# A change to a kernel

A Trainium2 kernel in raw Bass for eight cores. Each change is traced through the code before it is run; then its result is given, and at the end why.

## The inputs

From the reference program:

~~~python
D_MODEL = 2048
BATCH = 1
SEQ = 8192
DEPTH = 1
DEC_BATCH = 32
DEC_SEQ = 4
PAST_LEN = 16384
D_MIX = D_MODEL
D_ATTN = D_MIX // 2
D_CHUNK = D_MIX - D_ATTN
HEAD_DIM = 64
N_HEADS_A = D_ATTN // HEAD_DIM
CHUNK = 128
GROUP_WIDTH_B = 128
N_GROUPS_B = D_CHUNK // GROUP_WIDTH_B
DILATIONS = ((128, 1), (512, 4), (2048, 16))
MAX_WINDOW = 2048
BLOCK = 128
ROPE_THETA = 10000.0
EPS = 1e-6
NEG_INF = -1e30
SPLITS = (D_ATTN, 2 * D_ATTN, 3 * D_ATTN, 4 * D_ATTN, 4 * D_ATTN + D_CHUNK, 4 * D_ATTN + 2 * D_CHUNK)
D_IN = 4 * D_ATTN + 3 * D_CHUNK
def setup_inputs(seed: int = 0) -> dict:
    key = jax.random.key(seed)
    ks = jax.random.split(key, 14)
    wb = min(MAX_WINDOW, PAST_LEN)
    nrm = jax.random.normal
    f32 = jnp.float32
    return {
        'x_prompt': nrm(ks[0], (BATCH, SEQ, D_MODEL), f32),
        'x_sample': nrm(ks[1], (DEC_BATCH, DEC_SEQ, D_MODEL), f32),
        'cache_k': nrm(ks[2], (DEPTH, DEC_BATCH, wb, N_HEADS_A, HEAD_DIM), f32),
        'cache_v': nrm(ks[3], (DEPTH, DEC_BATCH, wb, N_HEADS_A, HEAD_DIM), f32),
        'norm_g': 1.0 + 0.02 * nrm(ks[4], (DEPTH, D_MODEL), f32),
        'w_in': nrm(ks[5], (DEPTH, D_MODEL, D_IN), f32) * D_MODEL ** -0.5,
        'ln_g': 1.0 + 0.02 * nrm(ks[6], (DEPTH, D_CHUNK), f32),
        'ln_b': 0.02 * nrm(ks[7], (DEPTH, D_CHUNK), f32),
        'w_s': nrm(ks[8], (DEPTH, N_GROUPS_B, CHUNK, CHUNK), f32) * CHUNK ** -0.5,
        'b_s': 1.0 + 0.02 * nrm(ks[9], (DEPTH, N_GROUPS_B, CHUNK), f32),
        'w_out': nrm(ks[10], (DEPTH, D_MIX, D_MODEL), f32) * D_MIX ** -0.5,
        'final_g': 1.0 + 0.02 * nrm(ks[11], (D_MODEL,), f32),
    }
~~~

## The kernel

This version passes the check below. Parts that the changes do not touch are left out, as marked.

~~~python
import numpy as np
from contextlib import ExitStack
import concourse.bass as bass
import concourse.mybir as mybir
from concourse.bass_utils import run_bass_kernel_spmd
F32, BF16 = mybir.dt.float32, mybir.dt.bfloat16
AF = mybir.ActivationFunctionType
ALU = mybir.AluOpType
AX = mybir.AxisListType
NCORES = 8
D = 2048
DIN = 7168
TOWN = 1024
THALO = 2048
EPS = 1e-6
SCALE = 0.125
C_Q, C_K, C_V, C_GA, C_U, C_VC, C_GB = 0, 1024, 2048, 3072, 4096, 5120, 6144
def sl(start, n, step):
    return slice(start, start + (n - 1) * step + 1, step)
class Arena:
    def __init__(self, ap, nwords):
        self.ap = ap
        self.n = nwords
        self.p = 0
    def f32(self, n):
        self.p = (self.p + 15) // 16 * 16
        a = self.ap[:, self.p:self.p + n]
        self.p += n
        assert self.p <= self.n, ("arena overflow", self.p, self.n)
        return a
    def bf(self, n):
        assert n % 2 == 0
        return self.f32(n // 2).bitcast(BF16)
def blk_rows(n):
    if n < 24:
        return 128, (n % 8) * 128
    return 16, 1024
PIECES = [C_K, C_K + 512, C_V, C_V + 512, C_VC, C_VC + 512, C_U, C_U + 512, C_Q, C_Q + 512]
SLOT = [1, 2, 0, 3, 1, 2, 0, 1, 2, 0]
SLOT_USE = [SLOT[:p].count(SLOT[p]) for p in range(10)]
PREV_PIECE = [max([q for q in range(p) if SLOT[q] == SLOT[p]], default=None) for p in range(10)]
CBLK = [24] + list(range(16, 24))
TSPLIT = ((0, 352), (352, 344), (696, 344))
def tile_list():
    def nat(n, p):
        return (p, n, blk_rows(n)[1], blk_rows(n)[0])
# ... lines 47 to 52 left out
    out += [nat(n, p) for n in CBLK for p in (4, 5)]
    out += [(p, cb, t0, nt) for p in (6, 7) for cb in range(4) for (t0, nt) in TSPLIT]
    out += [nat(n, p) for p in (8, 9) for n in range(16, 25)]
    return out
TILES = tile_list()
NT = len(TILES)
LAST_OF_P = [max(k for k, t in enumerate(TILES) if t[0] == p) for p in range(10)]
FIRST_OF_P = [min(k for k, t in enumerate(TILES) if t[0] == p) for p in range(10)]
ROPES = [k for k, t in enumerate(TILES) if t[0] in (0, 1, 8, 9)]
ROPE_OF = {k: r for r, k in enumerate(ROPES)}
NKR = sum(1 for k in ROPES if TILES[k][0] < 2)
KVT = [k for k, t in enumerate(TILES) if t[0] < 4]
VSCR = [k for k in KVT if TILES[k][0] >= 2 and TILES[k][1] < 24]
VSCR_OF = {k: i for i, k in enumerate(VSCR)}
OWN = [k for k in KVT if TILES[k][1] >= 16]
OWN_OF = {k: i for i, k in enumerate(OWN)}
OWNK = [k for k in OWN if TILES[k][0] < 2]
OWNV = [k for k in OWN if TILES[k][0] >= 2]
LAST_READ = {n: max(k for k in KVT if TILES[k][1] == n) for n in range(25)}
LAST_ROPE_OF_BLK = {n: max(ROPE_OF[k] for k in KVT if TILES[k][1] == n and TILES[k][0] < 2) for n in range(25)}
MULS = [k for k, t in enumerate(TILES) if t[0] in (6, 7)]
MUL_OF = {k: q for q, k in enumerate(MULS)}
FIRST_MID = next(k for k, t in enumerate(TILES) if t[1] == 8)
GCOLS = [('b', 0), ('b', 1)]
for _c in range(6):
    GCOLS += [('a', _c), ('b', _c + 2)]
GCOLS += [('a', 6), ('a', 7)]
GTILES = [(kind, c, t0, nt) for (kind, c) in GCOLS for (t0, nt) in TSPLIT]
NG = len(GTILES)
GPIECES = [(kind, 2 * q) for q in range(4) for kind in ('b', 'a')]
GPIECE_LAST = [max(g for g, t in enumerate(GTILES) if t[0] == kind and t[1] in (c, c + 1)) for (kind, c) in GPIECES]
def order_p():
    ev = [('W', 0), ('W', 1)]
    st = dict(x=0, s=0, t=0, fr=0)
    def build(n):
        while st['x'] <= min(n + 2, 24):
            ev.append(('X', st['x']))
            st['x'] += 1
            if st['x'] <= 2:
                ev.append(('S', st['s']))
                st['s'] += 1
        while st['s'] <= min(n + 1, 24):
            ev.append(('S', st['s']))
            st['s'] += 1
        ev.append(('T', n))
        st['t'] = n + 1
    roped = []
    muls = []
    for k, (p, b, t0, nt) in enumerate(TILES):
        if p < 4:
            while st['t'] <= (min(b + 1, 7) if k < FIRST_MID and p == 0 else b):
# ... lines 104 to 112 left out
        ev.append(('N', k))
        if roped and k - roped[0] >= 2:
            ev.append(('F', ROPE_OF[roped.pop(0)]))
        ev.append(('E', k))
        if k in ROPE_OF:
            roped.append(k)
        for q in range(4, 10):
            if k == LAST_OF_P[PREV_PIECE[q]] + 1:
# ... lines 121 to 129 left out
        if k == LAST_OF_P[3]:
            while roped:
                ev.append(('F', ROPE_OF[roped.pop(0)]))
            ev.append(('CI', 0))
        if p in (4, 5):
            pos = CBLK.index(b)
            if p == 4 and pos >= 1:
                ev.append(('R', pos - 1))
            if p == 5 and pos >= 3:
                ev.append(('M', pos - 3))
        if p == 6:
            i = k - FIRST_OF_P[6]
            if i == 0:
                ev.append(('R', 8))
            if i in (0, 1, 3):
                ev.append(('M', (6, 7, 0, 8)[i]))
        if k in MUL_OF:
            muls.append(k)
        if k >= FIRST_OF_P[6] + 4 and muls:
            ev.append(('D', muls.pop(0)))
            if len(muls) > 1:
                ev.append(('D', muls.pop(0)))
        if k == FIRST_OF_P[7]:
            ev.append(('TQ', 0))
    while roped:
        ev.append(('F', ROPE_OF[roped.pop(0)]))
    return ev
ORDERP = order_p()
def order_a():
    chunks = [(g, j) for g in range(NG - 3) for j in range(16)]
    ev, gpos, late, made = [], 0, [], 0
    ns, np_, su, gyu = 0, 0, [], {}
    for u in range(160):
        h, i = u // 20, u % 20
        if h < 7 and i == 10:
            ev.append(('QZ', h + 1))
        ev.append(('QK', u))
        if ns < 32 and u >= 4 + 4.65 * ns and ns - np_ < 2:
            ev.append(('SQ', ns))
            su.append(u)
            ns += 1
        if made < len(late) and late[made][0] <= u:
            ev.append(('GY', late[made][1]))
            gyu[late[made][1]] = u
            made += 1
        n = len(chunks) * (u + 1) // 160
        while gpos < n:
            g, j = chunks[gpos]
            m = min(n - gpos, 16 - j)
            ev.append(('G', g, j, j + m))
            gpos += m
            if j + m == 16:
                ev.append(('GE', g))
                late.append((u + 1, g))
        if u >= 2:
            ev.append(('PV', u - 2))
        if np_ < ns and u >= su[np_] + 3 and 2 <= gpos % 16 <= 13 and gyu.get(gpos // 16 - 1, u) < u:
            ev.append(('SP', np_, gpos // 16))
            np_ += 1
            if np_ % 2 == 0 and np_ // 2 + 1 < 16:
                ev.append(('CL', np_ // 2 + 1))
            if np_ == 32:
                ev.append(('WO', 8))
        if h >= 1 and i == 1:
            ev.append(('XC', h - 1))
        if h >= 1 and i in (2, 3, 4):
            ev.append(('FIN', h - 1, i - 2))
        if h >= 1 and i in (6, 7):
            ev.append(('FM', h - 1, i - 6))
        if late and made and u >= late[0][0] + (3 if GTILES[late[0][1]][0] == 'a' else 0):
            ev.append(('GM', late.pop(0)[1]))
            made -= 1
        if h >= 1 and i == 4:
            ev.append(('WO', h - 1))
        if gpos >= 16 * (GPIECE_LAST[5] + 1) and ('WO', 9) not in ev:
            ev.append(('WO', 9))
    ev += [('PV', 158), ('PV', 159), ('XC', 7)]
    ev += [('GY', g) for _, g in late[made:]]
    ev += [('GM', g) for _, g in late]
    for g in range(NG - 3, NG):
        ev += [('G', g, 0, 16), ('GE', g), ('GY', g)]
        if g == NG - 3:
            ev += [('FIN', 7, part) for part in range(3)] + [('FM', 7, e) for e in range(2)]
    ev += [('GM', g) for g in range(NG - 3, NG)]
    assert np_ == 32, np_
    order = [e[0] + str(e[1]) for e in ev if e[0] in ('GE', 'GY', 'GM')]
    assert all(order.index('GY%d' % g) < order.index('GE%d' % (g + 2)) for g in range(NG - 2))
    closed = {e[1]: n for n, e in enumerate(ev) if e[0] == 'FM'}
    assert all(closed[GTILES[e[1]][1]] < n for n, e in enumerate(ev) if e[0] == 'GM' and GTILES[e[1]][0] == 'a')
    assert all(order.index('GM%d' % g) < order.index('GY%d' % (g + 3)) for g in range(NG - 3))
    return ev
ORDERA = order_a()
SLOTS = [(e[0], e[1]) for e in ORDERA if e[0] in ('QK', 'SQ')]
SLOT_OF = {e: n for n, e in enumerate(SLOTS)}
SP_TILE = {e[1]: e[2] for e in ORDERA if e[0] == 'SP'}
SP_BEFORE = {g: max([it for it in SP_TILE if SP_TILE[it] < g], default=None) for g in range(NG)}
def build_program():
    nc = bass.Bass("TRN2", target_bir_lowering=False)
    def din(name, shape, dt=F32):
        return nc.dram_tensor(name, list(shape), dt, kind="ExternalInput").ap()
    def dout(name, shape, dt=F32):
        return nc.dram_tensor(name, list(shape), dt, kind="ExternalOutput").ap()
# ... lines 232 to 257 left out
    kscr = nc.dram_tensor("kscr", [4, 1024, 1024], BF16, kind="Internal").ap()
    vscr = nc.dram_tensor("vscr", [3072, 8 * 192], BF16, kind="Internal").ap()
    w_in_v = w_in.rearrange("(j p) c -> p j c", p=128)
    w_out_v = w_out.rearrange("(j p) c -> p j c", p=128)
    NW = 53200
    with ExitStack() as es:
        arena_t = es.enter_context(nc.sbuf_tensor("arena", [128, NW], F32))
        ps = es.enter_context(nc.psum_tensor("ps", [128, 4096], F32))
        psb = ps[:, :].bitcast(BF16)
        def sem(name):
            return es.enter_context(nc.semaphore(name))
        def sems(name, n):
            return [sem("%s%d" % (name, i)) for i in range(n)]
        A = Arena(arena_t, NW)
# ... lines 272 to 276 left out
        KT = A.bf(8 * 3072).rearrange("p (h t) -> p h t", h=8)
        xnT_mark = A.p
        xnT = A.bf(16 * 1040).rearrange("p (j t) -> p j t", j=16)
        aq_mark = A.p
        QTA = A.bf(8 * 1040).rearrange("p (h t) -> p h t", h=8)
        CT = A.bf(8 * 1040).rearrange("p (h t) -> p h t", h=8)
# ... lines 283 to 336 left out
        QZ = [A.bf(2 * 1024).rearrange("p (e t) -> p e t", e=2) for _ in range(2)]
# ... lines 338 to 342 left out
        WG = []
        for a in wg_marks:
            A.p = a
            WG.append(A.bf(16 * 256).rearrange("p (j c) -> p j c", j=16))
        KTq, Vc, WoK = [], [], []
        for a in (r_mark + 10240, r_mark + 2048):
# ... lines 349 to 363 left out
        def wo_rows(j):
            if 8 <= j < 15:
                return [KT[:, j - 8, 0:1024], KT[:, j - 8, 1024:2048]]
            if j == 15 or j < 2:
                a = {15: 0, 0: 2, 1: 4}[j]
                return [KT[:, a, 2048:3072], KT[:, a + 1, 2048:3072]]
            r = WoK[j - 2] if j < 6 else WoG[j - 6]
            return [r[:, 0:1024], r[:, 1024:2048]]
        XY = ps[:, 0:2048].rearrange("p (e t) -> p e t", e=2)
# ... lines 373 to 391 left out
        s_of = sems("own_out_landed", 3)
        s_ktr = sem("ktr_done")
        s_kt = sem("kt_done")
        s_v1 = sem("v_ones_set")
# ... lines 396 to 411 left out
        s_mix = sem("mix_full")
        s_mixd = sem("mix_done")
        s_tm = sem("chan_mul_done")
        s_tq = sem("tabq_in")
# ... lines 416 to 420 left out
        s_qzc = sem("qz_copied")
        s_g = sem("gate_full")
        s_gex = sem("gate_exp_step")
        s_gf = sem("gate_bank_free")
        s_gm = sem("gate_mul_done")
        s_wg = sems("wg_in", 3)
        s_sgs = sem("gate_samp_done")
        s_sgm = sem("gate_samp_mul_done")
# ... lines 429 to 457 left out
        def x_src(n):
            if n < 16:
                return x_halo[n * 128:(n + 1) * 128, :]
            return x_own[(n - 16) * 128:(n - 15) * 128, :] if n < 24 else x_samp[:, :]
        def own_src(b):
            return x_own[b * 128:(b + 1) * 128, :] if b < 8 else x_samp[:, :]
        def own_rows(b):
            return 128 if b < 8 else 16
        def nbank(k):
            return ps[:, (4 + k % 2) * 512:(5 + k % 2) * 512]
        def pst_of(n):
            return psb[:, (n % 2) * 2048:(n % 2 + 1) * 2048].rearrange("p (j t) -> p j t", j=16)
        def pk_of(r):
            s = r % 2
            return psb[:, (6 + s) * 1024:(6 + s) * 1024 + 512].rearrange("p (i t) -> p i t", i=4)
        def rope_bufs(r):
            s = r % 2
            return (raw[s], rt[s], rtmp[s], rob[s]) if r < NKR else (rawq[s], rtq[s], rtmpq[s], robq[s])
        def rope_tab(k):
            p, n, t0, nt = TILES[k]
            return tabs[n % 8] if p < 2 else tabq[:, n - 16, :]
        def rope_dst(k):
            p, n, t0, nt = TILES[k]
            h4 = 4 * (p % 2)
            if p >= 8:
                return QTA[:, h4:h4 + 4, t0:t0 + nt]
            if n == 24:
                return KTs[:, h4:h4 + 4, 0:16]
            lt = n * 128 if n < 16 else 2048 + t0
            return KT[:, h4:h4 + 4, lt:lt + 128]
        def mix_ps(pos):
            return ps[:, (pos % 2) * 1024:(pos % 2) * 1024 + 8 * own_rows((pos - 1) % 9)].rearrange("p (g t) -> p g t", g=8)
        def ps_slot(n):
            return ps[:, (4 + n % 2) * 512:(5 + n % 2) * 512]
        def ps_unit(u):
            return ps_slot(SLOT_OF['QK', u])
        def ps_sample(it):
            return ps_slot(SLOT_OF['SQ', it])[:, 0:72].rearrange("p (m q) -> p m q", m=9)
        def gbank(g):
            return ps[:, (6 + g % 2) * 512:(6 + g % 2) * 512 + GTILES[g][3]]
        def sample_out(it):
            c = (6 + (SP_TILE[it] + 1) % 2) * 512
            return ps[:, c:c + 8], ps[:, c + 8:c + 16]
        def gpiece(g):
            kind, c, t0, nt = GTILES[g]
            return GPIECES.index((kind, c // 2 * 2)), 128 * (c % 2)
        def unit_scores(u):
            i = u % 20
            if i < 4:
                return [(sl(4 * i + s, 128, 16), sl(4 * i + s, 64, 16), 128 * s, 64) for s in range(4)]
            if i == 4:
                return [(slice(1920, 2048), slice(0, 128), 0, 128), (slice(2944, 3072), slice(896, 1024), 256, 128)]
            if i < 12:
                m = i - 5
                return [(slice(2048 + 128 * m, 2176 + 128 * m), slice(128 * m, 128 * m + 256), 0, 256)]
            r = i % 4
            if i < 16:
                return [(sl(2048 + r, 128, 4), sl(r, 256, 4), 0, 256)]
            return [(sl(2560 + r, 128, 4), sl(512 + r, 128, 4), 0, 128), (sl(1536 + r, 128, 4), sl(r, 128, 4), 256, 128)]
        def unit_values(u, e):
            i = u % 20
# ... lines 519 to 530 left out
        def unit_mask(u):
            i = u % 20
            return mtab[:, 0 if i < 4 else 1 if i == 4 else 2 if i < 12 else 3 if i < 16 else 4, :]
        def tensor_program(E):
            E.wait_ge(s_const, 32)
            for ev in ORDERP:
                if ev[0] == 'T':
# ... lines 538 to 544 left out
                    for j in range(16):
                        ins = E.transpose(out=pst[:, j, 0:nt], in_=xn[n % 2][0:nt, j * 128:(j + 1) * 128], identity=ident[0:nt, 0:nt])
                    ins.then_inc(s_tr, 1)
                elif ev[0] == 'N':
                    k = ev[1]
                    p, b, t0, nt = TILES[k]
                    if p < 4:
                        E.wait_ge(s_xa, b + 1)
                        E.wait_ge(s_xb, b + 1)
                    E.wait_ge(s_win[SLOT[p]], 16 * (SLOT_USE[p] + 1))
                    if k >= 2:
                        E.wait_ge(s_natf, k - 1)
                    W = Wst[SLOT[p]]
                    for j in range(16):
                        if p in (6, 7):
                            ins = E.matmul(out=nbank(k)[:, 0:nt], lhsT=W[:, j, b * 128:(b + 1) * 128], rhs=xnT[:, j, t0:t0 + nt], start=(j == 0), stop=(j == 15))
                        else:
                            ins = E.matmul(out=nbank(k)[0:nt, :], lhsT=xnT[:, j, t0:t0 + nt], rhs=W[:, j, :], start=(j == 0), stop=(j == 15))
                    ins.then_inc(s_nat, 1)
                elif ev[0] == 'F':
                    r = ev[1]
                    nt = TILES[ROPES[r]][3]
                    E.wait_ge(s_rob, r + 1)
                    if r >= 2:
                        E.wait_ge(s_kt, r - 1)
                    pk = pk_of(r)
                    for i in range(4):
                        ins = E.transpose(out=pk[:, i, 0:nt], in_=rope_bufs(r)[3][0:nt, i * 128:(i + 1) * 128], identity=ident[0:nt, 0:nt])
                    ins.then_inc(s_ktr, 1)
                elif ev[0] == 'M':
                    pos = ev[1]
                    b = (pos - 1) % 9
                    nt = own_rows(b)
                    if pos == 0:
                        E.wait_ge(s_vns, 1)
                    else:
                        E.wait_ge(s_vcn, pos)
                    E.wait_ge(s_wm, 32)
                    if pos >= 2:
                        E.wait_ge(s_mixd, pos - 1)
                    for g in range(8):
                        if b < 8:
                            ins = E.matmul(out=mix_ps(pos)[:, g, :], lhsT=vcn[:, b, g * 128:(g + 1) * 128], rhs=WmT[:, g, :], start=True, stop=True)
                        else:
                            ins = E.matmul(out=mix_ps(pos)[:, g, :], lhsT=vcn[0:16, 8, g * 128:(g + 1) * 128], rhs=WmS[0:16, g, :], start=True, stop=True)
                    ins.then_inc(s_mix, 1)
            E.wait_ge(s_kt, len(ROPES))
            E.wait_ge(s_natf, NT)
            E.wait_ge(s_vsd2, 2)
            E.wait_ge(s_mixd, 9)
            for ev in ORDERA:
                if ev[0] == 'QK':
                    u = ev[1]
                    hp = u // 20
                    if u % 20 == 0:
                        E.wait_ge(s_qzc, 2 * hp + 2)
                    if u in (0, 20):
                        E.wait_ge(s_qz, 2 + u // 10)
                    n = SLOT_OF['QK', u]
                    if n >= 2:
                        E.wait_ge(s_exp, n - 1)
                    for kt, qs, c, nq in unit_scores(u):
                        ins = E.matmul(out=ps_unit(u)[:, c:c + 2 * nq].rearrange("p (e q) -> p e q", e=2), lhsT=KT[:, hp, kt], rhs=QZ[hp % 2][:, :, qs], start=True, stop=True)
                    ins.then_inc(s_qk, 1)
                elif ev[0] == 'PV':
                    u = ev[1]
                    hp = u // 20
                    if u % 20 == 0 and hp >= 1:
                        E.wait_ge(s_xc, hp)
                        E.wait_ge(s_yc, hp)
                    if u % 20 == 0:
                        E.wait_ge(s_vin[0], 16 * (hp + 1))
                    if u % 20 == 4:
                        E.wait_ge(s_vin[1], 16 * (hp + 1))
                    if u % 20 == 12:
                        E.wait_ge(s_vin[2], 48 * (hp + 1))
                    E.wait_ge(s_pt, u + 1)
                    for e in range(2):
                        for n, (vt, pc, oc) in enumerate(unit_values(u, e)):
                            ins = E.matmul(out=XY[:, e, oc], lhsT=Vt[:, vt, 64 * e:64 * e + 128], rhs=PTf[u % 3][:, pc], start=(u % 20 == 0 and n < 2), stop=False, skip_group_check=True)
                    ins.then_inc(s_pv, 1)
                elif ev[0] == 'G':
                    g, j0, j1 = ev[1], ev[2], ev[3]
                    kind, c, t0, nt = GTILES[g]
                    w, cs = gpiece(g)
                    if j0 == 0:
                        E.wait_ge(s_wg[w % 3], 16 * (w // 3 + 1))
                        if g >= 2:
                            E.wait_ge(s_gf, g - 1)
                        if SP_BEFORE[g] is not None:
                            E.wait_ge(s_sos, SP_BEFORE[g] + 1)
                    for j in range(j0, j1):
                        ins = E.matmul(out=gbank(g), lhsT=WG[w % 3][:, j, cs:cs + 128], rhs=xnT[:, j, t0:t0 + nt], start=(j == 0), stop=(j == 15))
                    if j1 == 16:
                        ins.then_inc(s_g, 1)
                elif ev[0] == 'SQ':
                    it = ev[1]
                    b, hp = it // 2 % 4, it // 8 * 2 + it % 2
                    E.wait_ge(s_kc[it // 2 % 2], 16 * (it // 4 + 1))
                    E.wait_ge(s_qs, 11)
                    n = SLOT_OF['SQ', it]
                    if n >= 2:
                        E.wait_ge(s_exp, n - 1)
                    for m in range(8):
                        E.matmul(out=ps_sample(it)[:, m, :], lhsT=KTq[it // 2 % 2][:, it % 2, 128 * m:128 * m + 128], rhs=QsBD[:, b, hp, :], start=True, stop=True)
                    E.matmul(out=ps_sample(it)[:, 8, :], lhsT=KTsP[:, hp, :], rhs=QsBD[:, b, hp, :], start=True, stop=True).then_inc(s_qk, 1)
                elif ev[0] == 'SP':
                    it, g = ev[1], ev[2]
                    hp = it // 8 * 2 + it % 2
# ... lines 654 to 659 left out
                    if g >= 1:
                        E.wait_ge(s_gf, g)
                    for m in range(8):
                        E.matmul(out=pN, lhsT=Vc[qi % 2][:, m, 128 * sub:128 * sub + 128], rhs=PTs[s][:, m, :], start=(m == 0), stop=False)
# ... lines 664 to 666 left out
            for b in range(9):
# ... lines 668 to 671 left out
                if b == 1:
                    E.wait_ge(s_exp, len(SLOTS))
                    E.wait_ge(s_gf, NG)
                    E.wait_ge(s_sos, 32)
                if b >= 2:
                    E.wait_ge(s_yf, b - 1)
                po = ps[:, (b % 2) * 2048:(b % 2 + 1) * 2048]
                parts = [(q, j) for q in range(4) for j in range(8, 16)] + [(q, j) for q in range(4) for j in range(8)]
                if b >= 1:
                    parts = [(q, j % 16) for q in range(4) for j in range(8, 24)]
                for n, (q, j) in enumerate(parts):
                    if b == 0 and q == 0:
                        if j == 8:
                            E.wait_ge(s_gm, NG)
                            E.wait_ge(s_sgm, 1)
                        if j == 0:
# ... lines 688 to 690 left out
                    rh = wo_rows(j)[q // 2][:, (q % 2) * 512:(q % 2 + 1) * 512]
                    ins = E.matmul(out=po[0:nt, q * 512:(q + 1) * 512], lhsT=lh, rhs=rh, start=(j == 8), stop=(j == 7))
                ins.then_inc(s_po, 1)
        def scalar_program(E):
            for ev in ORDERP:
# ... lines 696 to 705 left out
                elif ev[0] == 'T':
# ... lines 707 to 709 left out
                    if 8 <= n < 24:
                        E.wait_ge(s_nat, LAST_READ[n - 8] + 1)
                    E.activation(out=xnT[:, 0:8, tok0:tok0 + nt], in_=pst_of(n)[:, 0:8, 0:nt], func=AF.Copy).then_inc(s_xa, 1)
                elif ev[0] == 'F':
                    r = ev[1]
                    nt = TILES[ROPES[r]][3]
                    E.wait_ge(s_ktr, r + 1)
                    if r == NKR:
                        E.wait_ge(s_vcn, 8)
                        E.wait_ge(s_vcs, 16)
                    E.activation(out=rope_dst(ROPES[r]), in_=pk_of(r)[:, :, 0:nt], func=AF.Copy).then_inc(s_kt, 1)
                elif ev[0] == 'E':
                    k = ev[1]
                    p, n, t0, nt = TILES[k]
                    cc = 512 * (p % 2)
                    E.wait_ge(s_nat, k + 1)
                    if k in ROPE_OF:
                        r = ROPE_OF[k]
                        if r >= 2:
                            E.wait_ge(s_rt, r - 1)
# ... lines 730 to 779 left out
            for ev in ORDERA:
                if ev[0] == 'QK':
                    u = ev[1]
                    if u == 0:
                        E.wait_ge(s_ktr, len(ROPES))
                    E.wait_ge(s_qk, SLOT_OF['QK', u] + 1)
                    if u >= 3:
# ... lines 787 to 791 left out
                    if hp >= 1:
                        E.wait_ge(s_fm, 4 * hp)
                    E.activation(out=XYc[0], in_=XY[:, 0, :], func=AF.Copy).then_inc(s_xc, 1)
                elif ev[0] == 'FIN' and ev[2] == 0:
                    hp = ev[1]
                    E.wait_ge(s_xc, hp + 1)
                    if hp >= 1:
                        E.wait_ge(s_fm, 4 * hp)
                    E.activation(out=rD[0:64, :], in_=XYc[0][64:128, :], func=AF.Ln).then_inc(s_ln, 1)
                elif ev[0] == 'FIN' and ev[2] == 1:
                    hp = ev[1]
                    E.wait_ge(s_yc, hp + 1)
                    E.activation(out=rD[64:128, :], in_=XYc[1][0:64, :], func=AF.Ln).then_inc(s_ln, 1)
                elif ev[0] == 'FIN':
                    hp = ev[1]
                    E.wait_ge(s_ln, 2 * hp + 2)
                    E.activation(out=rD, in_=rD, func=AF.Exp, scale=-1.0).then_inc(s_rd, 1)
                elif ev[0] == 'GE':
                    g = ev[1]
                    nt = GTILES[g][3]
                    x = gx[g % 2][:, 0:nt]
                    E.wait_ge(s_g, g + 1)
                    if g >= 2:
                        E.wait_ge(s_gf, g - 1)
                    E.activation(out=x, in_=gbank(g), func=AF.Exp, scale=-1.0).then_inc(s_gex, 1)
                    E.wait_ge(s_gex, 3 * g + 1)
                    E.activation(out=x, in_=x, func=AF.Ln, bias=1.0).then_inc(s_gex, 1)
                    E.wait_ge(s_gex, 3 * g + 2)
                    E.activation(out=x, in_=x, func=AF.Exp, scale=-1.0).then_inc(s_gex, 1)
                elif ev[0] == 'SQ':
                    it = ev[1]
                    s = it % 2
                    E.wait_ge(s_qk, SLOT_OF['SQ', it] + 1)
                    if it >= 2:
                        E.wait_ge(s_spv, it - 1)
                    E.activation(out=PTs[s], in_=ps_sample(it), func=AF.Exp, scale=SCALE).then_inc(s_exp, 1)
            for b in range(9):
                nt = own_rows(b)
                s = b % 2
                c = 20 + 4 * s
                E.wait_ge(s_yf, b + 1)
                E.activation(out=xst3[s][0:nt, :], in_=yf[s][0:nt, :], func=AF.Square, accum_out=sm[0:nt, c:c + 1]).then_inc(s_yss, 1)
                E.wait_ge(s_yms, b + 1)
                E.activation(out=sm[0:nt, c + 2:c + 3], in_=sm[0:nt, c + 1:c + 2], func=AF.Sqrt).then_inc(s_ysd, 1)
        def vector_program(E):
            E.wait_ge(s_gbc, 16)
            for ev in ORDERP:
# ... lines 839 to 849 left out
                elif ev[0] == 'T':
# ... lines 851 to 853 left out
                    if 8 <= n < 24:
                        E.wait_ge(s_nat, LAST_READ[n - 8] + 1)
                    E.tensor_copy(out=xnT[:, 8:16, tok0:tok0 + nt], in_=pst_of(n)[:, 8:16, 0:nt]).then_inc(s_xb, 1)
                elif ev[0] == 'E' and ev[1] in ROPE_OF:
                    k = ev[1]
                    r = ROPE_OF[k]
                    p, n, t0, nt = TILES[k]
                    raw_, rt_, rtmp_, rob_ = rope_bufs(r)
                    tb = rope_tab(k)
                    rw4 = raw_.rearrange("p (h two f) -> p h two f", h=8, two=2)
                    tm4 = rtmp_.rearrange("p (h two f) -> p h two f", h=8, two=2)
                    SN = tb[0:nt, 64:96].unsqueeze(1).to_broadcast([nt, 8, 32])
                    SP = tb[0:nt, 96:128].unsqueeze(1).to_broadcast([nt, 8, 32])
# ... lines 867 to 871 left out
                    if r >= 2:
                        E.wait_ge(s_rob, r - 1)
                        ok = [o for o in OWNK if ROPE_OF[o] <= r - 2]
                        if ok:
                            E.wait_ge(s_rof, len(ok))
                    E.tensor_tensor(out=tm4[0:nt, :, 0, :], in0=rw4[0:nt, :, 1, :], in1=SN, op=ALU.mult).then_inc(s_rtmp, 1)
                    E.tensor_tensor(out=tm4[0:nt, :, 1, :], in0=rw4[0:nt, :, 0, :], in1=SP, op=ALU.mult).then_inc(s_rtmp, 1)
                    E.wait_ge(s_rt, r + 1)
                    E.wait_ge(s_rtmp, 2 * r + 2)
                    if r >= 2:
                        E.wait_ge(s_ktr, r - 1)
                    E.tensor_tensor(out=rob_[0:nt, :], in0=rt_[0:nt, :], in1=rtmp_[0:nt, :], op=ALU.add).then_inc(s_rob, 1)
                elif ev[0] == 'E' and TILES[ev[1]][0] == 5:
                    k = ev[1]
                    p, n, t0, nt = TILES[k]
                    pos = CBLK.index(n)
                    c0 = 48 + 8 * (pos % 2)
# ... lines 889 to 920 left out
                elif ev[0] == 'M':
# ... lines 922 to 925 left out
                    if pos == 0:
                        E.wait_ge(s_kt, NKR)
                        E.wait_ge(s_rof, len(OWNK))
                    if b < 8:
                        E.tensor_tensor(out=CT[:, :, b * 128:(b + 1) * 128], in0=mix_ps(pos), in1=bsb, op=ALU.add).then_inc(s_mixd, 1)
                    else:
                        E.tensor_tensor(out=CT[:, :, 1024:1040].rearrange("p g (b t) -> p g b t", b=4), in0=mix_ps(pos).rearrange("p g (b t) -> p g b t", b=4),
                                        in1=bsb[:, :, 0:4].unsqueeze(2).to_broadcast([128, 8, 4, 4]), op=ALU.add).then_inc(s_mixd, 1)
                elif ev[0] == 'D':
                    k = ev[1]
                    p, cb, t0, nt = TILES[k]
                    q = MUL_OF[k]
                    E.wait_ge(s_natf, k + 1)
                    if q == 0:
                        E.wait_ge(s_mixd, 9)
                    c = CT[:, 4 * (p % 2) + cb, t0:t0 + nt]
                    E.tensor_tensor(out=c, in0=c, in1=sil[q % 5][:, 0:nt], op=ALU.mult).then_inc(s_tm, 1)
            E.memset(QsBD.rearrange("p b h q -> p (b h q)"), 0.0).then_inc(s_qs, 1)
            E.wait_ge(s_kt, len(ROPES))
            E.memset(QZ[0][64:128, 0], 0.0).then_inc(s_qz, 1)
            E.memset(QZ[0][0:64, 1], 0.0).then_inc(s_qz, 1)
# ... lines 947 to 956 left out
            for ev in ORDERA:
# ... lines 958 to 976 left out
                elif ev[0] == 'FM':
# ... lines 978 to 980 left out
                    for par in range(2):
                        cs = slice(512 * par, 512 * par + 512)
                        E.tensor_tensor(out=QTA[npp, hp, sl(par, 512, 2)], in0=XYc[e][npp, cs], in1=rD[npp, cs], op=ALU.mult).then_inc(s_fm, 1)
                elif ev[0] == 'GY':
                    g = ev[1]
                    nt = GTILES[g][3]
                    E.wait_ge(s_gex, 3 * g + 3)
                    if g >= 3:
                        E.wait_ge(s_gm, g - 2)
                    E.tensor_tensor(out=gy[g % 3][:, 0:nt], in0=gbank(g), in1=gx[g % 2][:, 0:nt], op=ALU.mult).then_inc(s_gf, 1)
                elif ev[0] == 'GM':
                    g = ev[1]
                    kind, c, t0, nt = GTILES[g]
                    y = gy[g % 3][:, 0:nt]
                    E.wait_ge(s_gf, g + 1)
                    if kind == 'b':
                        a = CT[:, c, t0:t0 + nt]
                        E.tensor_tensor(out=a, in0=a, in1=y, op=ALU.mult).then_inc(s_gm, 1)
                    else:
                        E.wait_ge(s_fm, 4 * (c + 1))
                        nq = min(nt, 1024 - t0)
                        if nq < nt:
                            E.tensor_copy(out=SGs[:, c, :], in_=y[:, nq:nt]).then_inc(s_sgs, 1)
                        a = QTA[:, c, t0:t0 + nq]
                        E.tensor_tensor(out=a, in0=a, in1=y[:, 0:nq], op=ALU.mult).then_inc(s_gm, 1)
                elif ev[0] == 'SQ':
# ... lines 1007 to 1011 left out
                    E.tensor_reduce(out=PTsum[s][:, 0:8], in_=PTs[s].rearrange("p m q -> p q m"), axis=AX.X, op=ALU.add).then_inc(s_ssum, 1)
                elif ev[0] == 'SP':
                    it = ev[1]
                    s = it % 2
# ... lines 1016 to 1026 left out
            for b in range(9):
                nt = own_rows(b)
                s = b % 2
                c = 20 + 4 * s
                po = ps[:, s * 2048:(s + 1) * 2048]
                E.wait_ge(s_po, b + 1)
                E.wait_ge(s_x3[s], 16 * (b // 2 + 1))
# ... lines 1034 to 1043 left out
        def load_gate(E, w):
            kind, c = GPIECES[w]
            c0 = (C_GB if kind == 'b' else C_GA) + 128 * c
            E.dma_start(out=WG[w % 3], in_=w_in_v[:, :, c0:c0 + 256]).then_inc(s_wg[w % 3], 16)
        def load_cache_v(E, qi):
            cs = slice(256 * (qi // 4), 256 * (qi // 4) + 256)
            E.dma_start(out=Vc[qi % 2][:, 0:4, :], in_=cv[qi % 4, 1536:2048, cs].rearrange("(i r) c -> i r c", r=4)).then_inc(s_vc[qi % 2], 16)
            E.dma_start(out=Vc[qi % 2][:, 4:8, :], in_=cv[qi % 4, :, cs].rearrange("(i r) c -> i r c", r=16)[:, 0:4]).then_inc(s_vc[qi % 2], 16)
        def load_cache_kt(E, qi):
            cs = slice(256 * (qi // 4), 256 * (qi // 4) + 256)
            E.dma_start_transpose(out=KTq[qi % 2], in_=kscr[qi % 4, :, cs]).then_inc(s_kc[qi % 2], 16)
        def cast_cache(E, b, part):
            if part == 0:
                E.dma_start(out=kscr[b, 0:512, :].rearrange("(r i) c -> r i c", r=4), in_=ck[b, 1536:2048, :].rearrange("(i r) c -> r i c", r=4)).then_inc(s_pck, 16)
            else:
                E.dma_start(out=kscr[b, 512:1024, :].rearrange("(r i) c -> r i c", r=4), in_=ck[b].rearrange("(i r) c -> r i c", r=16)[0:4]).then_inc(s_pck, 16)
        def gpsimd_program(E):
# ... lines 1061 to 1064 left out
            for ev in ORDERP:
# ... lines 1066 to 1072 left out
                elif ev[0] == 'E' and ev[1] in ROPE_OF:
                    k = ev[1]
                    r = ROPE_OF[k]
                    p, n, t0, nt = TILES[k]
                    raw_, rt_, rtmp_, rob_ = rope_bufs(r)
                    C = rope_tab(k)[0:nt, 0:64].unsqueeze(1).to_broadcast([nt, 8, 64])
# ... lines 1079 to 1096 left out
                elif ev[0] == 'PG':
                    if ev[1] == 0:
                        E.wait_ge(s_mixd, 9)
                        E.wait_ge(s_tm, len(MULS))
                        E.dma_start(out=mtab.rearrange("p m f -> p (m f)"), in_=mtab_d).then_inc(s_mtin, 16)
                        E.dma_start(out=masks.rearrange("p b m q -> p (b m q)"), in_=masks_d).then_inc(s_mkin, 16)
# ... lines 1103 to 1127 left out
            for ev in ORDERA:
                if ev[0] == 'CL':
                    qi = ev[1]
                    E.wait_ge(s_spv, 2 * (qi - 1))
                    load_cache_v(E, qi)
                elif ev[0] == 'SP':
                    it = ev[1]
                    b, hp, s = it // 2 % 4, it // 8 * 2 + it % 2, it % 2
                    E.wait_ge(s_sos, it + 1)
                    for e in range(2):
                        a = QTA[64 * e:64 * e + 64, hp, 1024 + 4 * b:1028 + 4 * b]
                        E.tensor_copy(out=a, in_=os_[s][64 * e:64 * e + 64, 4 * e:4 * e + 4]).then_inc(s_sout, 1)
                elif ev[0] == 'GE':
                    for w in range(3, 8):
                        if ev[1] == GPIECE_LAST[w - 3] + 1:
                            E.wait_ge(s_g, GPIECE_LAST[w - 3] + 1)
                            load_gate(E, w)
                elif ev[0] == 'WO':
                    if ev[1] < 7:
                        E.wait_ge(s_qk, SLOT_OF['QK', 20 * ev[1] + 19] + 1)
                    elif ev[1] == 8:
                        E.wait_ge(s_spv, 32)
                    else:
                        E.wait_ge(s_g, GPIECE_LAST[5] + 1)
                    for j in {0: (8,), 1: (9, 15), 2: (10,), 3: (11, 0), 4: (12,), 5: (13, 1), 6: (14,), 8: (2, 3, 4, 5), 9: (6, 7)}[ev[1]]:
                        halves = wo_rows(j)
# ... lines 1154 to 1159 left out
        def load_v(E, hp, part):
            cs = slice(hp * 192, hp * 192 + 192)
            if part == 0:
                E.dma_start(out=Vt[:, 0:16, :], in_=vscr[0:2048, cs].rearrange("(k r) c -> k r c", r=16)).then_inc(s_vin[0], 16)
            elif part == 1:
                E.dma_start(out=Vt[:, 16:25, :], in_=vscr[1920:3072, cs].rearrange("(m p) c -> p m c", p=128)).then_inc(s_vin[1], 16)
            else:
                for m in range(3):
                    E.dma_start(out=Vt[:, 25 + 4 * m:29 + 4 * m, :], in_=vscr[1536 + 512 * m:2048 + 512 * m, cs].rearrange("(k r) c -> k r c", r=4)).then_inc(s_vin[2], 16)
        def sync_program(E):
            E.dma_start(out=gbc, in_=norm_g.partition_broadcast(128)).then_inc(s_gbc, 16)
            for ev in ORDERP:
# ... lines 1172 to 1180 left out
                elif ev[0] == 'E':
                    k = ev[1]
                    p, n, t0, nt = TILES[k]
                    cc = 512 * (p % 2)
                    if k in VSCR_OF:
# ... lines 1186 to 1188 left out
                    if k in OWN_OF:
                        o = OWN_OF[k]
                        if p < 2:
                            dst = k_own[t0:t0 + 128, cc:cc + 512] if n < 24 else k_samp[:, cc:cc + 512]
                            E.wait_ge(s_rof, OWNK.index(k) + 1)
                        else:
                            dst = v_own[t0:t0 + 128, cc:cc + 512] if n < 24 else v_samp[:, cc:cc + 512]
                            E.wait_ge(s_vf, OWNV.index(k) + 1)
                        E.dma_start(out=dst, in_=of[o % 3][0:nt, :]).then_inc(s_of[o % 3], 16)
# ... lines 1198 to 1228 left out
            E.dma_start(out=fgb, in_=final_g.partition_broadcast(128)).then_inc(s_fg, 16)
            E.wait_ge(s_g, NG)
            for b in range(11):
                if b < 9:
# ... lines 1233 to 1247 left out
        def _(E):
            tensor_program(E)
        @block.scalar
        def _(E):
            scalar_program(E)
        @block.vector
        def _(E):
            vector_program(E)
        @block.gpsimd
        def _(E):
            gpsimd_program(E)
        @block.sync
        def _(E):
            sync_program(E)
    return nc
def _host_constants(c):
# ... lines 1264 to 1267 left out
    for blk in range(25):
# ... lines 1269 to 1274 left out
        ang = (pos.astype(np.float32)[:, None] * inv[None, :]).astype(np.float32)
        cs, sn = np.cos(ang).astype(np.float32), np.sin(ang).astype(np.float32)
        tab[:, blk, 0:32] = cs
        tab[:, blk, 32:64] = cs
# ... lines 1279 to 1281 left out
    gpos = 1024 * c - 2048 + np.arange(3072)
# ... lines 1283 to 1308 left out
_CACHE = {}
def kernel(x_prompt, x_sample, cache_k, cache_v, norm_g, w_in, ln_g, ln_b, w_s, b_s, w_out, final_g):
# ... lines 1311 to 1353 left out
    R = res.results
# ... lines 1355 to 1364 left out
~~~

## The check

Each version is built for the chip and then run in the instruction-level simulator with its race detector on. The run must end, and the outputs must be finite and agree with the reference within bounds. A version can fail by a data race, a semaphore race, a deadlock, NaN or inf, wrong values, a read of memory that it has not written, or a refusal by the build. The simulator fills memory that was never written with NaN and refuses most reads of bytes that still belong to an earlier tile.

## Change 1, to the kernel above

~~~diff
--- before.py
+++ after.py
@@ -73,13 +73,13 @@
 MULS = [k for k, t in enumerate(TILES) if t[0] in (6, 7)]
 MUL_OF = {k: q for q, k in enumerate(MULS)}
 FIRST_MID = next(k for k, t in enumerate(TILES) if t[1] == 8)
-GCOLS = [('b', 0), ('b', 1)]
-for _c in range(6):
-    GCOLS += [('a', _c), ('b', _c + 2)]
-GCOLS += [('a', 6), ('a', 7)]
+GCOLS = [('b', _c) for _c in range(4)]
+for _c in range(4):
+    GCOLS += [('a', _c), ('b', _c + 4)]
+GCOLS += [('a', _c) for _c in range(4, 8)]
 GTILES = [(kind, c, t0, nt) for (kind, c) in GCOLS for (t0, nt) in TSPLIT]
 NG = len(GTILES)
-GPIECES = [(kind, 2 * q) for q in range(4) for kind in ('b', 'a')]
+GPIECES = [('b', 0), ('b', 2), ('a', 0), ('b', 4), ('a', 2), ('b', 6), ('a', 4), ('a', 6)]
 GPIECE_LAST = [max(g for g, t in enumerate(GTILES) if t[0] == kind and t[1] in (c, c + 1)) for (kind, c) in GPIECES]
 def order_p():
     ev = [('W', 0), ('W', 1)]
@@ -151,19 +151,24 @@
                 ev.append(('D', muls.pop(0)))
         if k == FIRST_OF_P[7]:
             ev.append(('TQ', 0))
+    ev += [('GP', 0), ('GP', 1), ('F', ROPE_OF[roped.pop(0)]), ('GP', 2)]
     while roped:
         ev.append(('F', ROPE_OF[roped.pop(0)]))
     return ev
 ORDERP = order_p()
 def order_a():
-    chunks = [(g, j) for g in range(NG - 3) for j in range(16)]
-    ev, gpos, late, made = [], 0, [], 0
-    ns, np_, su, gyu = 0, 0, [], {}
+    chunks = [(g, j) for g in range(3, NG - 3) for j in range(16)]
+    ev, gpos, late, made = [('GE', 0)], 0, [], 0
+    ns, np_, su, gyu = 0, 0, [], {2: 2}
     for u in range(160):
         h, i = u // 20, u % 20
         if h < 7 and i == 10:
             ev.append(('QZ', h + 1))
         ev.append(('QK', u))
+        if u < 3:
+            ev += ([('GE', 1)], [('GY', 0), ('GE', 2)], [('GY', 1), ('GY', 2)])[u]
+        if 3 <= u < 6:
+            ev.append(('GM', u - 3))
         if ns < 32 and u >= 4 + 4.65 * ns and ns - np_ < 2:
             ev.append(('SQ', ns))
             su.append(u)
@@ -180,11 +185,11 @@
             gpos += m
             if j + m == 16:
                 ev.append(('GE', g))
-                late.append((u + 1, g))
+                late.append((max(u + 1, 6), g))
         if u >= 2:
             ev.append(('PV', u - 2))
-        if np_ < ns and u >= su[np_] + 3 and 2 <= gpos % 16 <= 13 and gyu.get(gpos // 16 - 1, u) < u:
-            ev.append(('SP', np_, gpos // 16))
+        if np_ < ns and u >= su[np_] + 3 and 2 <= gpos % 16 <= 13 and gyu.get(gpos // 16 + 2, u) < u:
+            ev.append(('SP', np_, gpos // 16 + 3))
             np_ += 1
             if np_ % 2 == 0 and np_ // 2 + 1 < 16:
                 ev.append(('CL', np_ // 2 + 1))
@@ -201,7 +206,7 @@
             made -= 1
         if h >= 1 and i == 4:
             ev.append(('WO', h - 1))
-        if gpos >= 16 * (GPIECE_LAST[5] + 1) and ('WO', 9) not in ev:
+        if gpos >= 16 * (GPIECE_LAST[5] - 2) and ('WO', 9) not in ev:
             ev.append(('WO', 9))
     ev += [('PV', 158), ('PV', 159), ('XC', 7)]
     ev += [('GY', g) for _, g in late[made:]]
@@ -494,7 +499,8 @@
         def ps_sample(it):
             return ps_slot(SLOT_OF['SQ', it])[:, 0:72].rearrange("p (m q) -> p m q", m=9)
         def gbank(g):
-            return ps[:, (6 + g % 2) * 512:(6 + g % 2) * 512 + GTILES[g][3]]
+            bank = g if g < 3 else 6 + g % 2
+            return ps[:, bank * 512:bank * 512 + GTILES[g][3]]
         def sample_out(it):
             c = (6 + (SP_TILE[it] + 1) % 2) * 512
             return ps[:, c:c + 8], ps[:, c + 8:c + 16]
@@ -571,6 +577,15 @@
                     for i in range(4):
                         ins = E.transpose(out=pk[:, i, 0:nt], in_=rope_bufs(r)[3][0:nt, i * 128:(i + 1) * 128], identity=ident[0:nt, 0:nt])
                     ins.then_inc(s_ktr, 1)
+                elif ev[0] == 'GP':
+                    g = ev[1]
+                    kind, c, t0, nt = GTILES[g]
+                    w, cs = gpiece(g)
+                    E.wait_ge(s_mixd, 9)
+                    E.wait_ge(s_wg[w], 16)
+                    for j in range(16):
+                        ins = E.matmul(out=gbank(g), lhsT=WG[w][:, j, cs:cs + 128], rhs=xnT[:, j, t0:t0 + nt], start=(j == 0), stop=(j == 15))
+                    ins.then_inc(s_g, 1)
                 elif ev[0] == 'M':
                     pos = ev[1]
                     b = (pos - 1) % 9
@@ -612,6 +627,8 @@
                     if u % 20 == 0 and hp >= 1:
                         E.wait_ge(s_xc, hp)
                         E.wait_ge(s_yc, hp)
+                    if u == 0:
+                        E.wait_ge(s_gf, 3)
                     if u % 20 == 0:
                         E.wait_ge(s_vin[0], 16 * (hp + 1))
                     if u % 20 == 4:
@@ -810,6 +827,8 @@
                     g = ev[1]
                     nt = GTILES[g][3]
                     x = gx[g % 2][:, 0:nt]
+                    if g == 0:
+                        E.wait_ge(s_ktr, len(ROPES))
                     E.wait_ge(s_g, g + 1)
                     if g >= 2:
                         E.wait_ge(s_gf, g - 1)
~~~

### Trace

1. The hunks, in order.
- GCOLS/GPIECES: gate columns become b0–b3, a0, b4, a1, b5, a2, b6, a3, b7, a4–a7. This touches WG slots `w % 3` and GPIECE_LAST.
- order_p: appends GP 0, GP 1, one F, GP 2, then the remaining F.
- order_a: chunks start at g=3. GE/GY/GM of tiles 0–2 are placed by hand at u=0..5, `late` is clamped to 6, and the SP tile index is shifted by 3, as is the WO 9 threshold.
- gbank: tiles 0–2 use PSUM banks 0–2.
- Tensor: new GP branch (s_mixd, s_wg, s_g), and PV 0 waits `s_gf` 3.
- Scalar: GE 0 waits s_ktr.

2. Pieces and slots. Column positions give GPIECE_LAST = 5, 11, 20, 23, 32, 35, 41, 47. Reloads: w=3 at GE 6 (first used g=15), w=4 at GE 12 (g=24), w=5 at GE 21 (g=27), w=6 at GE 24 (g=36), w=7 at GE 33 (g=42). Each waits `s_g >= GPIECE_LAST[w - 3] + 1`, so the slot's last reader is done and the load precedes the first use. WO 9 waits s_g >= 36. Piece 5 is still the last tenant of slot 2, and the threshold 16*33 matches local tile 32, which is g=35.

3. GP at the end of order_p. At the end `roped` holds two entries, because each trip pops the one two tiles back. The order is therefore GP 0, GP 1, F(last-1), GP 2, F(last). Could banks 0–2 still be in use? They held pst and mix_ps. The N events of block 24 waited `s_xa` and `s_xb` to 25, and GP waits `s_mixd` 9, so both kinds of tenant are drained. nbank is in 4–5 and pk in 6–7, which are disjoint. Each accumulation has `start=(j == 0)` in a bank of its own. PSUM is safe here.

4. GP's `s_wg[w]` wait with w=0. The first loads of WG sit in partly omitted gpsimd lines. Whether they wait on s_kt, which GP now precedes, cannot be seen; nothing rests on it.

5. order_a's assertions, with 672 chunks, so gpos = floor(4.2(u+1)). SQ 31 comes at u=149, since 4+144.15 rounds up. Local tile 39 closes at u=152, its GY is at 153, and at u=154 gpos=651, remainder 11, so SP 31 fits. SQ 30 at 144 has SP by 147 or 150. Thus np_ reaches 32. Each complete tile from g=4 to g=43 gives an SP window two units after its close, against one SQ per 4.65 units. GY before GE+2: GY 1 at u=2 precedes GE 3 at u=3, and GY 2 precedes GE 4 at u=7. For 'a' tiles: g=12 closes at u=38 with FM 0 at 26–27; g=42 closes at 152 with FM 6 at 146–147. GM 0 at u=3 precedes GY 3 at u=6. The Python assertions hold.

6. SP indices. `SP_TILE` = gpos//16+3 is the open tile, sample_out uses the other of banks 6 and 7, and SP waits `s_gf >= g`, meaning tiles before g are consumed. The guard looks at gpos//16+2, the tile just before. This is consistent.

7. XY takes banks 0–3. PV 0 clears and writes banks 0–1 while tiles 0–2 may be there. The new `E.wait_ge(s_gf, 3)` before it requires GY 0–2, each of which follows its GE. The bank handover is ordered.

8. Scalar's GE 0 is the first event of ORDERA. It waits s_ktr for all ropes and s_g >= 1; both are tensor events issued before its ORDERA and need no scalar action later than F. gx's and gy's addresses are in omitted lines, so aliasing is not judged.

9. Now the first units, engine by engine. At u=0 the count is n = 672*1//160 = 4, so the list begins GE0, QK0, GE1, G(3,0,4). At u=1: QK1, GY0, GE2, G(3,4,8). At u=2: QK2, GY1, GY2, G(3,8,12), PV0.
The G branch is unchanged: with j0 == 0, `if g >= 2: E.wait_ge(s_gf, g - 1)`. For g=3 this is s_gf >= 2, so GY 0 and GY 1 must have completed. Before the change, the first G events were g=0 and 1 with no such wait, and tile 3 opened well after GY 1. Now the wait stands in the tensor stream right after QK 0 and ahead of QK 1 and QK 2.

10. Can GY 0 and GY 1 complete with tensor stopped there? `s_gf` is incremented only in vector's GY. GY 1 needs s_gex >= 6 from GE 1. Scalar runs GE 0, QK 0, GE 1: s_g already counts GP 0–2 and QK 0 has been issued, so both gate exponentials finish. Scalar alone does not block.
Vector walks ORDERA in order, with QK0 and QK1 before GY0 and QK2 before GY1. Does vector act at QK? Its first branches are omitted. PV waits `s_pt` u+1, distinct from `s_exp`. Scalar writes the exponentials, and unit_mask yields a slice of mtab to be applied. The printed gpsimd ORDERA branches are CL, SP, GE and WO, so none produces s_pt there. Vector's printed SQ branch does its post-exponential work at the SQ event itself. Masking at vector's QK event, behind a wait on the unit's exponential, is the reading that fits the two-unit delay of PV.

11. The cycle under that reading: tensor at G(3,0,4) waits s_gf >= 2. Vector at QK 1, before GY 0, waits for scalar's exponential of unit 1. Scalar at QK 1 waits `s_qk` >= SLOT_OF['QK', 1] + 1 = 2. Tensor's QK 1 stands behind G(3,0,4). Even GY 0 is not reached, so s_gf stays 0. The Trainium skill describes the 64-deep TensorE queue as only pulling LDWEIGHTS ahead, with MATMULs kept in program order, so QK 1 does not slip past the blocked G. No timing opens the cycle.

12. Could the wait be satisfied otherwise? s_gf has no other incrementer in the printed code, and the G branch has no exception for g=3, although bank 7 was never held by tile 1 under the new gbank. The only escape is vector masking at the PV event instead, since then GY 0 and GY 1 need only GE 0 and GE 1.

13. Remaining places. GE 2 waits s_gf >= 1 behind QK 1, which is a further link on the same path. QsBD, SQ and FM timings are otherwise intact. The final G 45–47 use banks 7, 6, 7 with s_gf 44–46, and their GYs precede them.

14. Weighing: slot reloads, PSUM handover and assertions close. The early G(3), waiting for GY 1 while that sits behind QK 1 and QK 2, stops tensor, scalar and vector on every schedule, provided vector masks at QK. Hidden placements of gx, gy and the first WG loads are lesser doubts. The forecast is a deadlock at the start of the attention phase.

Verdict before the run: it deadlocks (chance of passing: 11 in 100).

### Result

The version deadlocked.

~~~text
DeadlockException: Deadlock detected!
simulate(): machine quiescent with 5 timeline(s) still parked — deadlock:
  Core 0: DVE waits for ACT, ACT waits for PE, PE waits for DVE.
  Core 0: DVE is stuck at I-10999 (EventSemaphore, just before kernel.py:995): exp_done (Sem177) is 1 and must be >= 2. ACT I-8909 (Activation, kernel.py:805) would add 1, but comes 1 instruction after I-8908, where ACT is stuck; 190 more instructions would add to it.
  Core 0: ACT is stuck at I-8908 (EventSemaphore, just before kernel.py:805): qk_done (Sem176) is 1 and must be >= 2. PE I-4172 (Matmult, kernel.py:622) would add 1, but comes 8 instructions after I-4164, where PE is stuck; 190 more instructions would add to it.
  Core 0: PE is stuck at I-4164 (EventSemaphore, just before kernel.py:654): gate_bank_free (Sem167) is 0 and must be >= 2. DVE I-11002 (TensorTensor, kernel.py:1009) would add 1, but comes 3 instructions after I-10999, where DVE is stuck; 47 more instructions would add to it.
  Core 0: SP is stuck at I-12920 (EventSemaphore, just before kernel.py:1182): pv_done (Sem179) is 0 and must be >= 4. PE I-4196 (Matmult, kernel.py:641) would add 1, but comes 32 instructions after I-4164, where PE is stuck; 159 more instructions would add to it.
  Core 0: PL is stuck at I-12458 (EventSemaphore, just before kernel.py:1158): s_os_done (Sem191) is 0 and must be >= 1. DVE I-11050 (TensorTensor, kernel.py:1041) would add 1, but comes 51 instructions after I-10999, where DVE is stuck; 31 more instructions would add to it.
~~~

## Trying a fix

Steps 9 to 11 found it: gate_bank_free is 0 and G(3) needs 2, exp_done and qk_done are 1 and need 2. Tiles 3 and 4 open banks 7 and 6, which tiles 0 to 2 never held, so the G branch must require `s_gf` only from g=5.

~~~diff
--- before.py
+++ after.py
@@ -647,5 +647,5 @@
                     if j0 == 0:
                         E.wait_ge(s_wg[w % 3], 16 * (w // 3 + 1))
-                        if g >= 2:
+                        if g >= 5:
                             E.wait_ge(s_gf, g - 1)
                         if SP_BEFORE[g] is not None:
~~~

QK 1 and QK 2 can follow G(3), so GY 0 to GY 2 run before PV 0 needs them. Banks 6 and 7 were emptied by the `s_kt` wait before ORDERA. From g=5 the wait still counts the tile two earlier. The remaining risk is a hidden alias of gy, first written earlier now, or a fault later in the attention phase that the deadlock hid. The wait order traced there holds. Chance of passing: 85 in 100.

The patched version passed the check.

The pass confirms that the ring is gone, that the order and bank use of the early gate tiles hold in the simulator, and that the feared `gy` alias brought no fault. The patched version was not run on a chip. It cures the fault: the wait skipped for tiles 3 and 4 guarded no gate data, and the change is kept whole. "must require `s_gf` only from g=5" is too strong: tile 4's wait, for 3, is already met by PV 0's `E.wait_ge(s_gf, 3)`.

## Why change 1 failed

The rule comes from the code and the message: a wait must not stand before work that its own increment needs. Before the change, tiles 0 and 1 were the first G events and skipped the wait, and tile 3 opened well after GY 1. A chip would hang too (not run): the Trainium skill lists unsatisfiable semaphore waits as a cause of hangs.

The trace in hindsight. The forecast was right, by the right cause. Steps 9 to 11 decided it, and hold.

Step 7 is false in "PV 0 clears and writes banks 0–1": the loop `for e in range(2)` also writes `XY[:, 1]`, banks 2–3. Its `E.wait_ge(s_gf, 3)` stands. Step 4's "nothing rests on it" is false: `GP 0` waits for its weights before the last two F events, so a load held until every `s_kt` increment would have deadlocked there. PE passed that point in the failing run. Step 1's "u=0..5" is loose: `GE 0` is put in the list before the loop over u, as steps 8 and 9 have it.

Steps 10 to 12 rested on left-out vector lines, guessing that vector waits for the exponential at its QK event; DVE's line of the message confirms the wait. The GE 2 link of step 13 stays in the patched version and did no harm there. That version's pass also settles, for the simulator, the doubts about the gate-weight loads and the `gx` and `gy` placement.

To carry over. When the first tiles of a double-buffered sequence move to other banks and another point of the program, recheck the guard that exempts the first users: find which tile now first uses each bank, and whether the release its wait asks for lies behind work queued after that wait.
